# A change to a kernel

A Trainium2 kernel in raw Bass. Each change is traced through the code before it is run; then its result is given, and at the end why.

## The inputs

From the reference program:

~~~python
D_MODEL = 1024
BATCH = 1
SEQ = 256
DEPTH = 2
HEAD_DIM = 64
Q_BLOCK = 128
ROPE_THETA = 10000.0
NORM_EPS = 1e-6
A_HEADS = 8
A_KV_HEADS = 2
IDX_HEADS = 4
IDX_DIM = 64
DSA_TOPK = 256
B_HEADS = 8
B_KV_HEADS = 2
SWA_WINDOW = 128
C_HEADS = 8
C_KV_HEADS = 2
CMP_STRIDE = 16
CMP_LEN = 2 * CMP_STRIDE
CMP_HIDDEN = 128
SLC_BLOCK = 64
SLC_TOPN = 16
NSA_WINDOW = 512
D_HEADS = 8
Q_LORA = 256
KV_LORA = 128
NOPE_DIM = 64
ROPE_DIM = 32
V_DIM = 64
N_EVEN = (DEPTH + 1) // 2
N_ODD = DEPTH // 2
AB_SPLITS = (A_HEADS * HEAD_DIM, A_KV_HEADS * HEAD_DIM, A_KV_HEADS * HEAD_DIM, IDX_HEADS * IDX_DIM, IDX_DIM, IDX_HEADS, A_HEADS * HEAD_DIM, B_HEADS * HEAD_DIM, B_KV_HEADS * HEAD_DIM, B_KV_HEADS * HEAD_DIM, B_HEADS * HEAD_DIM)
AB_COLS = sum(AB_SPLITS)
AB_WIDTH = (A_HEADS + B_HEADS) * HEAD_DIM
CD_SPLITS = (C_HEADS * HEAD_DIM,) + (C_KV_HEADS * HEAD_DIM,) * 6 + (C_HEADS * 3, C_HEADS * HEAD_DIM, Q_LORA, KV_LORA, ROPE_DIM, D_HEADS * V_DIM)
DEPTH_2 = 1
N_MOD = 6
def setup_inputs(seed=0):
    out = dict(first_inputs(seed))
    for name, value in second_inputs(seed + 1).items():
        if name != "x":
            out[name + "_2"] = value
    return out
def setup_inputs(seed=0):
    import zlib
    import numpy as np
    out = dict(_drawn_inputs(seed))
    spreads = {}
    factors = {'a_qk_norm': 8.0,
     'a_kidx_norm': 3.982,
     'b_qk_norm': 8.0,
     'b_sinks': 64.0,
     'cd_norm': 4.69,
     'c_q_norm': 8.0,
     'c_k_norm': 8.0,
     'c_cmp_pe': 4.367,
     'd_q_lat_norm': 8.0,
     'd_kv_lat_norm': 7.853,
     'd_nope_norm': 8.0,
     'd_rope_norm': 8.0,
     'norm1_g_2': 40.739,
     'lambda_q1_2': 8.0,
     'lambda_k1_2': 8.0,
     'lambda_q2_2': 3.318,
     'lambda_k2_2': 8.0,
     'subln_g_2': 200.0,
     'pool_scale_2': 4.389,
     'norm2_g_2': 24.718,
     'b_router_group_2': 44.443,
     'b_router_expert_2': 48.363,
     'final_g_2': 25.505}
    for name, (base, spread) in spreads.items():
        noise = np.random.default_rng([zlib.crc32(name.encode()), seed]).standard_normal(out[name].shape)
        drawn = base * np.exp(spread * noise) if base else spread * noise
        out[name] = jnp.asarray(drawn.astype(out[name].dtype))
    for name, factor in factors.items():
        out[name] = (out[name] * factor).astype(out[name].dtype)
    return out
~~~

## The kernel

This version passes the check below. Parts that the changes do not touch are left out, as marked.

~~~python
import math
from contextlib import ExitStack
import numpy as np
import concourse.bass as bass
from concourse import mybir
P = 128
D = 1024
SEQ = 256
NT = SEQ // P
KD = D // P
HD = 64
NEG = -1.0e30
# ... lines 13 to 27 left out
AB_WIDTHS = [452, 384, 512, 512, 512, 512]
AB_AT = [sum(AB_WIDTHS[:c]) for c in range(6)]
# ... lines 30 to 33 left out
CD_WIDTHS = [512, 440, 512, 256, 512, 512]
CD_AT = [sum(CD_WIDTHS[:c]) for c in range(6)]
# ... lines 36 to 41 left out
AB, AB_N = columns(AB_ORDER)
# ... lines 43 to 58 left out
UNITS = ([("B", g, t) for t in range(NT) for g in range(2)] + [("A", g, t) for t in range(NT) for g in range(2)],
# ... lines 60 to 62 left out
ALL_UNITS = [u for part in UNITS for u in part]
U0 = [0, 8, 16, 20, 24]
def build(nc, x, ab_w, ab_out_w, cd_w, cmp_w1, cmp_w2, uq_w, ukv_w, cd_out_w, ada_w, ada_b, in_w, pool_mt, pool_w,
# ... lines 66 to 69 left out
    with ctx:
        def sb(name, shape, dt=F32):
            return ctx.enter_context(nc.sbuf_tensor(name, shape, dt))
# ... lines 73 to 88 left out
        def upto(name, n):
            return sem(name), before_stage.get(name, 0) + n
        def sem(name):
            name = stage_of.get(name, name)
            if name not in made:
                made[name] = ctx.enter_context(nc.semaphore("s_" + name))
            return made[name]
# ... lines 96 to 98 left out
        Y = sb("Y", [P, NT, AB_N])
# ... lines 100 to 102 left out
        PTB = sb("PTB", [P, 2, 2, 512])
# ... lines 104 to 115 left out
        rc = sb("rc", [P, 24 * 4])
        sk = sb("sk", [P, 24 * 4])
        top8 = sb("top8", [P, 8])
        tmp = sb("tmp", [P, 512])
# ... lines 120 to 130 left out
        banks = ctx.enter_context(nc.psum_tensor("banks", [P, 8, 512], F32))
        bank = [banks[:, i, :] for i in range(8)]
# ... lines 133 to 136 left out
        extra = sb("extra", [P, D])
# ... lines 138 to 145 left out
        scrB = PTB[:, :, :, :].rearrange("p a b n -> p (a b n)")
# ... lines 147 to 150 left out
        yacc = [Y[:, t, D:2 * D] for t in range(NT)]
        hid, sig = [QT[:, 4 * i:4 * i + 4, :] for i in range(2)]
        def ada_acc(c):
# ... lines 154 to 160 stand in the diff
        XG = part(0, 1024, KD)
        GX = part(1024, 1024)[:, 0, :]
# ... lines 163 to 173 left out
        def add_cols(tag, w, total, some=None, k=KD):
            for c in range(*(some or (0, -(-total // 512)))):
                n = min(512, total - 512 * c)
                chunks.append((f"{tag}{c}", [(0, k * n, k, rows(w, k)[:, :, 512 * c:512 * c + n])],
                               (f"{tag}_mm", 2 * c + 2)))
        def add_piece(tag, w, at, widths, c):
            n = widths[c]
            chunks.append((f"{tag}{c}", [(0, KD * n, KD, rows(w, KD)[:, :, at[c]:at[c] + n])], (f"{tag}_mm", 2 * c + 2)))
        def add_ada(lo, hi):
# ... lines 183 to 208 stand in the diff
        index = {c[0]: i for i, c in enumerate(chunks)}
        NFRONT = len(chunks)
# ... lines 211 to 229 left out
        def index_relu(t, odd):
            K = P * (t + 1)
            a = 3584 + 512 * t + 2 * K * odd
            return mod_flat[:, a:a + 2 * K].rearrange("p (h k) -> p h k", h=2)
        def expert_weight(e, s, j):
            if isinstance(e, int) and e == 2 and j == 0:
                halves = [PB[:, :, :].rearrange("p a n -> p (a n)"), PTB[:, :, :, :].rearrange("p a b n -> p (a b n)")]
# ... lines 237 to 241 left out
        def expert_landed(eng, e, s, i, j):
            if isinstance(e, int) and e == 2 and j < 2:
                eng.wait_ge(*upto(f"ahead{j}", (32, 16)[j]))
# ... lines 245 to 267 left out
        def gathered_landed(eng, q, s, j):
# ... lines 269 to 274 left out
            ahead = {(2, 0): ("ahead0", 32), (2, 1): ("ahead1", 16), (2, 2): ("ahead2", 48), (3, 0): ("ahead3", 32)}
            if (e, j) in ahead:
                eng.wait_ge(*upto(*ahead[e, j]))
# ... lines 278 to 280 left out
        def score_of(u, h):
            kind, g, t = ALL_UNITS[u]
            K = SEQ if (t or kind == "E") else P
            return bank[2 * (u % 2) + h // 2][:, (h % 2) * K:(h % 2 + 1) * K]
        @block.sync
        def _(sp):
# ... lines 287 to 292 left out
            for i, (name, parts, _) in enumerate(chunks):
# ... lines 294 to 308 left out
                if name == "win0":
                    sp.wait_ge(*upto("pv", U0[3]))
# ... lines 311 to 318 left out
            for j in range(6):
                if j == 4:
                    sp.wait_ge(*upto("pT", U0[4]))
                    sp.wait_ge(*upto("pv", U0[4]))
# ... lines 323 to 330 left out
            sp.dma_start(mod_flat[:, D:5 * D].rearrange("p (k n) -> p k n", k=KD), srcs[1](2)).then_inc(sem("ahead1"), 16)
# ... lines 332 to 358 left out
            with sp.If(crowded == 0):
# ... lines 360 to 362 left out
                sp.dma_start(SMB[:, KD:KD + D].unsqueeze(1), down2[:, 2:3, :]).then_inc(sem("ahead2"), 16)
# ... lines 364 to 419 left out
        def _(act):
            def sumsq(src, dst, name, scratch):
                act.activation(scratch, src, ACT.Square, accum_out=dst).then_inc(sem(name), 1)
            def turned_rows(tag, t, col=None):
                act.wait_ge(*upto(tag + "_T", 2 * t + 1))
                ts = slice(t * P, (t + 1) * P)
                if col is None:
                    act.activation(hT[:, 0:4, ts], bank[4 + 2 * t][:, :].rearrange("p (k n) -> p k n", k=4), ACT.Copy)\
                       .then_inc(sem(tag + "_Ta"), 1)
                    return
                a = SM[col][0]
                for k in range(4):
                    ins = act.activation(hT[:, k, ts], bank[4 + 2 * t][:, k * P:(k + 1) * P], ACT.Copy,
                                         scale=SMB[:, a + k:a + k + 1])
                ins.then_inc(sem(tag + "_Ta"), 1)
            def evac_cols(tag, total, own=None):
                for c in range(-(-total // 512)):
                    n = min(512, total - 512 * c)
                    act.wait_ge(*upto(tag + "_mm", 2 * c + 1))
                    act.activation(Y[:, 0, 512 * c:512 * c + n], bank[(2 * c) % 4][:, 0:n], ACT.Copy)\
                       .then_inc(sem(tag + "_Pa"), 1)
                    if own is not None and c >= own:
                        act.wait_ge(*upto(tag + "_Pv", c))
                        act.wait_ge(*upto(tag + "_mm", 2 * c + 2))
                        act.activation(Y[:, 1, 512 * c:512 * c + n], bank[(2 * c + 1) % 4][:, 0:n], ACT.Copy)\
                           .then_inc(sem(tag + "_Pv"), 1)
                    yield c
            def squares_of_x(name, t):
                sumsq(X[:, t, :], st[:, t:t + 1], name + "_ss", Y[:, t, D:2 * D])
            exps = [0]
            def exp_unit(u):
                kind, g, t = ALL_UNITS[u]
                K = SEQ if (t or kind == "E") else P
# ... lines 453 to 455 left out
                scale = 96 ** -0.5 if kind == "D" else 0.125
                for h in range(4):
                    act.activation(PB[:, u % 2, h * K:(h + 1) * K], score_of(u, h), ACT.Exp,
# ... lines 459 to 462 left out
            def evac_PT(u):
                nb = 1 if ALL_UNITS[u][2] == 0 and ALL_UNITS[u][0] != "E" else 2
# ... lines 465 to 471 stand in the diff
                early()
                exp_unit(lo + 1)
                for u in range(lo, hi):
                    evac_PT(u)
                    if u + 2 < hi:
                        exp_unit(u + 2)
                    after(u)
# ... lines 479 to 482 left out
            for t in range(NT):
                turned_rows("abx", t, "ab_col")
            act.wait_ge(*upto("ld_s", 16))
            act.activation(cs[:, 1, :], small("c_col"), ACT.Silu).then_inc(sem("c_e"), 1)
            def take(tag, at, widths, c, t, b, how=ACT.Copy):
# ... lines 488 to 490 left out
            def take_ab(c, t, how=ACT.Copy):
                take("abin", AB_AT, AB_WIDTHS, c, t, t, how)
# ... lines 493 to 509 left out
            act.activation(QT[:, 10:12, :], bank[4][:, :], ACT.Copy).then_inc(sem("abi_Ta"), 1)
            act.wait_ge(*upto("abi_T", 2))
            act.activation(QT[:, 12, :], bank[5][:, 0:256], ACT.Copy).then_inc(sem("abi_Ta"), 1)
# ... lines 513 to 521 left out
            act.activation(QT[:, 8:10, :], bank[4][:, :], ACT.Copy).then_inc(sem("abB_Ta"), 1)
            for i in range(2):
                act.wait_ge(*upto("abB_T", 2 + i))
                act.activation(QT[:, 4 + 2 * i:6 + 2 * i, :], bank[5 + i][:, :], ACT.Copy).then_inc(sem("abB_Ta"), 1)
# ... lines 526 to 528 left out
            for i in range(2):
                act.wait_ge(*upto("abA_T", 1 + i))
                act.activation(QT[:, 2 * i:2 * i + 2, :], bank[2 + i][:, :], ACT.Copy).then_inc(sem("abA_Ta"), 1)
# ... lines 532 to 558 left out
            act.activation(tmp[:, 0:128], bank[5][:, 0:128], ACT.Copy).then_inc(sem("cmp_c"), 1)
# ... lines 560 to 570 left out
            for half in range(2):
                act.wait_ge(*upto("ukv_mm", half + 1))
                b3 = bank[2 + half][:, :].rearrange("p (h d) -> p h d", h=4)
                act.activation(Dk[:, 0, :].rearrange("p (h d) -> p h d", h=8)[:, 4 * half:4 * half + 4, 0:64],
                               b3[:, :, 0:64], ACT.Copy).then_inc(sem("d_a"), 1)
                act.activation(Dv[:, 0, 256 * half:256 * half + 256].rearrange("p (h d) -> p h d", h=4),
                               b3[:, :, 64:128], ACT.Copy).then_inc(sem("d_a"), 1)
# ... lines 578 to 580 left out
            act.activation(Dq[0][:, 0:512], bank[7][:, :], ACT.Copy).then_inc(sem("d_a"), 1)
            act.wait_ge(*upto("uq_mm", 2))
            for t in range(NT):
                act.activation(Dq[t][:, 512:768], bank[2][:, 256 * t:256 * t + 256], ACT.Copy).then_inc(sem("d_a"), 1)
# ... lines 585 to 596 left out
            act.activation(QT[:, 4:6, :], bank[4][:, :], ACT.Copy).then_inc(sem("cdc_Ta"), 1)
            act.wait_ge(*upto("cdc_T", 3))
            act.activation(QT[:, 2:4, :], bank[7][:, :], ACT.Copy).then_inc(sem("cdc_Ta"), 1)
# ... lines 600 to 609 left out
            def turned_compressed():
                for t in range(NT):
                    act.wait_ge(*upto("c_T", t + 1))
                    act.activation(scrB[:, P * t:P * t + P], bank[4 + t][:, 0:P], ACT.Copy).then_inc(sem("c_Ta"), 1)
# ... lines 614 to 636 left out
            for j in range(0, 4, 2):
                act.wait_ge(*upto("eq_T", j + 1))
                act.activation(QT[:, 2 * j:2 * j + 2, :], bank[4 + j % 4][:, :], ACT.Copy).then_inc(sem("eq_Ta"), 1)
            def heads_squared(t):
                act.wait_ge(*upto("post", U0[3] + 2 * t + 2))
# ... lines 642 to 662 left out
            def take_tokens(q, half):
                act.wait_ge(*upto("g_x", 2 * q + half + 3))
                act.wait_ge(*upto("g_gu", 4 * q))
                act.activation(XG[:, 4 * half:4 * half + 4, :],
                               bank[3 * half][:, :].rearrange("p (k n) -> p k n", k=4), ACT.Copy).then_inc(sem("g_xc"), 1)
# ... lines 668 to 672 left out
            def take_hidden(e):
# ... lines 674 to 676 left out
                act.activation(HG, hidden_psum(e // 4)[:, 0:128], ACT.Copy).then_inc(sem("g_hc"), 1)
            act.wait_ge(*upto("g_x", 1))
            act.activation(GX[:, 0:512], bank[0][:, :], ACT.Copy).then_inc(sem("g_rowa"), 1)
# ... lines 680 to 702 left out
        def _(v):
# ... lines 704 to 707 left out
            def link(ins, name="dve"):
                go(ins, name)
                v.wait_ge(*upto(name, count[name]))
# ... lines 711 to 719 left out
            def turned_rows(tag, t, col=None):
                v.wait_ge(*upto(tag + "_T", 2 * t + 2))
                dst = hT[:, 4:8, t * P:(t + 1) * P]
                src = bank[5 + 2 * t][:, :].rearrange("p (k n) -> p k n", k=4)
                if col is None:
                    go(v.tensor_copy(dst, src), tag + "_Tv")
                else:
                    a = SM[col][0]
                    go(v.tensor_tensor(dst, src, bc_dim(SMB[:, a + 4:a + 8], 4, P), ALU.mult), tag + "_Tv")
            def evac_cols(tag, total, cs_):
                for c in cs_:
                    n = min(512, total - 512 * c)
                    v.wait_ge(*upto(tag + "_mm", 2 * c + 2))
                    go(v.tensor_copy(Y[:, 1, 512 * c:512 * c + n], bank[(2 * c + 1) % 4][:, 0:n]), tag + "_Pv")
# ... lines 734 to 767 left out
            def heads(ap, n, d=HD):
                return ap.rearrange("p (h d) -> p h d", h=n)
            def bc_heads(ap, n, d=HD, rws=P):
                return ap.unsqueeze(1).to_broadcast([rws, n, d])
            def bc_dim(ap, n, d=HD, rws=P):
                return ap.unsqueeze(2).to_broadcast([rws, n, d])
# ... lines 774 to 785 left out
            def max_unit(u):
                kind, g, t = ALL_UNITS[u]
                K = SEQ if (t or kind == "E") else P
                v.wait_ge(*upto("score", u + 1))
                o = slice(4 * u, 4 * u + 4)
                scale = 96 ** -0.5 if kind == "D" else 0.125
                b = 2 * (u % 2)
                link(v.tensor_reduce(mx[:, o].rearrange("p (g r) -> p g r", g=2),
                                     banks[:, b:b + 2, 0:2 * K].rearrange("p g (r k) -> p g r k", r=2), AX.X, ALU.max))
# ... lines 795 to 803 left out
            def post(u):
                kind, g, t = ALL_UNITS[u]
# ... lines 806 to 811 left out
                link(v.reciprocal(rc[:, o], sm[:, o]))
                if kind in "SW":
                    j = 1 if kind == "S" else 2
                    gt = gates[:, t, :].rearrange("p (g r j) -> p g r j", g=2, j=3)[:, :, 2 * g:2 * g + 2, j]
                    rg = rc[:, o].rearrange("p (g r) -> p g r", g=2)
                    link(v.tensor_tensor(rg, rg, gt, ALU.mult))
                if kind == "E":
# ... lines 819 to 829 stand in the diff
                    return
                got = tmp[:, 0:256].rearrange("p (g n) -> p g n", g=2)
                def both(a):
                    return Y[:, t, a:a + 512].rearrange("p (g n) -> p g n", g=2)[:, :, 128 * g:128 * g + 128]
                if kind in "AB":
                    z = both(AB["za" if kind == "A" else "zb"])
                    link(v.tensor_tensor(z, z, got, ALU.mult), "post")
                elif kind == "S":
                    link(v.tensor_tensor(both(0), both(0), got, ALU.add), "post")
                else:
                    link(v.tensor_tensor(both(0), both(0), got, ALU.add))
                    z = both(CD["zc"])
                    link(v.tensor_tensor(z, z, both(0), ALU.mult), "post")
            def attention(part, between=None, after=lambda u: None, early=lambda: None):
                lo, hi = U0[part], U0[part + 1]
                max_unit(lo)
                max_unit(lo + 1)
                early()
                for u in range(lo, hi):
                    if u + 2 < hi:
                        max_unit(u + 2)
                    if between is not None:
                        between(u)
                    post(u)
                    after(u)
            def weigh(c, ks=range(KD)):
                if ks[0] == 0:
                    arrived(v, f"ada{c}")
                    if c > 1:
                        v.wait_ge(*upto("ada_s", c - 1))
                w = weights(f"ada{c}")[:, :].rearrange("p (k n) -> p k n", k=KD)
                acc = ada_acc(c)
                for k in ks:
                    by = cs[:, 1, k:k + 1]
                    if k == 0:
                        ins = v.tensor_scalar(acc, w[:, k, :], by, None, ALU.mult)
                    else:
                        ins = v.scalar_tensor_tensor(out=acc, in0=w[:, k, :], scalar=by, in1=acc, op0=ALU.mult, op1=ALU.add)
                    link(ins, "ada_mm" if k == KD - 1 else "dve")
            def ada(c):
                v.wait_ge(*upto("ada_s", c + 1))
                v.wait_ge(*upto("ld_b", 16 if c < 7 else 32 if c < 10 else 48))
                cols = mod_flat[:, 512 * c:512 * c + 512]
                link(v.tensor_tensor(cols, cols, ada_bank(c)[:, :], ALU.add), "ada_v")
            def expert_rows(u):
                if u == U0[3]:
                    arrived(v, "pool")
                    link(v.scalar_tensor_tensor(out=MOD[:, 4, :], in0=MOD[:, 4, :], scalar=1.0,
                                                in1=weights("pool")[:, 2560:2560 + D], op0=ALU.add, op1=ALU.mult),
# ... lines 879 to 952 left out
            def sliding_keys(t):
                v.wait_ge(*upto("ab_sq", 3 + t))
                a = 32 * t + 3
                link(v.tensor_reduce(st[:, a:a + 2], heads(scrA[:, 256 + P * t:384 + P * t], 2), AX.X, ALU.add))
                means(2, 1.0 / HD, a=a)
                evacuated(1, t)
                z = Y[:, t, AB["kb"]:AB["kb"] + 128]
                rooted_heads(z, 2, a, ((0, 2, 3),))
                rope(heads(z, 2), 2, tab("cos64", t, 64), tab("sin64", t, 64), 64,
                     heads(extra[:, P * t:P * t + P], 2), heads(extra[:, 256 + P * t:384 + P * t], 2), "ab_k")
            def queries(c, t):
                v.wait_ge(*upto("ab_sq", 2 * c + t + 1))
                a, at = 32 * t + (5, 13)[c - 2], (1024, 0)[c - 2] + 512 * t
                link(v.tensor_reduce(st[:, a:a + 8], heads(scrA[:, at:at + 512], 8), AX.X, ALU.add))
                means(8, 1.0 / HD, a=a)
                evacuated(c, t)
                z = Y[:, t, AB_AT[c]:AB_AT[c] + 512]
                rooted_heads(z, 8, a, ((0, 8, (1, 0)[c - 2]),))
                rope(heads(z, 8), 8, tab("cos64", t, 64), tab("sin64", t, 64), 64,
                     heads(scrB[:, 512 * t:512 * t + 512], 8), heads(scrB[:, 1024 + 512 * t:1536 + 512 * t], 8),
# ... lines 973 to 975 left out
            def index_sum(t):
                K, wi, work = P * (t + 1), Y[:, t, AB["wi"]:AB["wi"] + 4], index_scores(t)
# ... lines 978 to 984 left out
                link(v.tensor_tensor(work[:, K - P:K], work[:, K - P:K], const("causal"), ALU.add))
            def choose_keys(t):
                index_sum(t)
                K, work = P * (t + 1), index_scores(t)
# ... lines 989 to 992 left out
                link(v.tensor_tensor(work[:, K - P:K], work[:, K - P:K], const("causal"), ALU.add))
                link(v.tensor_copy(dmask[:, t, 0:K], work), "dmask")
# ... lines 995 to 1002 left out
                queries(3, t)
            choose_keys(1)
# ... lines 1005 to 1012 stand in the diff
                if n == 0:
                    weigh(2)
                elif n == 1:
                    ada(1)
                    weigh(3)
                elif n == 2:
                    ada(2)
                elif n == 3:
                    weigh(4, range(0, 4))
                elif n == 4:
                    ada(3)
                elif n == 6:
                    weigh(4, range(4, 8))
# ... lines 1026 to 1033 stand in the diff
                     for half in range(2)]
            go(v.memset(cmp_x[1][:, :, 15, :], 0.0), "cmp_in")
            v.wait_ge(*upto("cda_T", 1))
            for half in range(2):
                for g in range(2):
                    n = 16 - half
# ... lines 1040 to 1046 stand in the diff
                link(v.tensor_reduce(s0[:, 3:7], heads(scrA[:, 256 * t:256 * t + 256], 4), AX.X, ALU.add))
                for i, n in enumerate((256, 128, 32)):
                    go(v.tensor_scalar(m0[:, i:i + 1], s0[:, i:i + 1], 1.0 / n, EPS, ALU.mult, ALU.add), "dve")
# ... lines 1050 to 1056 left out
            def rope_keys(t):
                r0, z = rs[:, 8 * t:8 * t + 8], Y[:, t, CD["ks"]:CD["ks"] + 256]
                link(v.tensor_tensor(heads(z, 4), heads(z, 4), bc_dim(r0[:, 3:7], 4), ALU.mult))
                for i in range(2):
                    half, g = heads(z[:, 128 * i:128 * i + 128], 2), small("gain_cd")[:, 64 * i + 64:64 * i + 128]
# ... lines 1062 to 1067 left out
                rope(heads(z, 4), 4, tab("cos64", t, 64), tab("sin64", t, 64), 64,
                     heads(scrB[:, 1536:1792], 4), heads(scrB[:, 1792:2048], 4), None)
                go(v.tensor_copy(heads(Dk[:, t, :], 8)[:, :, 64:96], bc_heads(kr, 8, 32)), "cd_ksw")
# ... lines 1071 to 1080 left out
            def query_sums(t):
                v.wait_ge(*upto("qc_sq", t + 1))
                a = 16 + 8 * t
                link(v.tensor_reduce(st[:, a:a + 8], heads(scrA[:, 1024 + 512 * t:1536 + 512 * t], 8), AX.X, ALU.add))
                means(8, 1.0 / HD, a=a)
            def rope_queries(t):
                rooted()
                v.wait_ge(*upto("cdin_Pv" if t else "cdin_Pa", 3))
                z = heads(Y[:, t, CD["qc0"]:CD["qc0"] + 512], 8)
                link(v.tensor_tensor(z, z, bc_dim(rs[:, 16 + 8 * t:24 + 8 * t], 8), ALU.mult))
                link(v.tensor_tensor(z, z, bc_heads(small("gain_cd")[:, 0:64], 8), ALU.mult))
                rope(z, 8, tab("cos64", t, 64), tab("sin64", t, 64), 64,
                     heads(qt_flat[:, 3584:4096], 8), heads(qt_flat[:, 3072:3584], 8), "cd_qc")
# ... lines 1094 to 1133 left out
            def compressed_shift(t):
                s0 = st[:, 24 * t:24 * t + 24]
                v.wait_ge(*upto("c_score", t + 1))
                pc = tmp[:, 128 * t:128 * t + 128].rearrange("p (h n) -> p h n", h=8)
# ... lines 1138 to 1144 left out
                link(v.tensor_tensor(pc[:, :, 0:N_CMP], pc[:, :, 0:N_CMP], bc_dim(s0[:, 0:8], 8, N_CMP), ALU.subtract), "c_shift")
            def compressed_sums(t):
                s0 = st[:, 24 * t:24 * t + 24]
                pc = tmp[:, 128 * t:128 * t + 128].rearrange("p (h n) -> p h n", h=8)
# ... lines 1149 to 1157 left out
            def compressed_outputs():
                for t in range(NT):
                    compressed_sums(t)
                for t in range(NT):
                    v.wait_ge(*upto("c_pv", t + 1))
                    link(v.tensor_tensor(heads(Y[:, t, 0:512], 8), heads(bank[6 + t][:, :], 8),
                                         bc_dim(st[:, 24 * t + 16:24 * t + 24], 8), ALU.mult), "c_done")
# ... lines 1165 to 1168 left out
            attention(1, early=compressed_outputs)
            v.wait_ge(*upto("cd_z", NT))
# ... lines 1171 to 1179 stand in the diff
                link(v.tensor_tensor_reduce(tmp[:, 0:64], SMB[:, a + 128 * i:a + 128 * i + 64],
                                            SMB[:, a + 128 * i + 64:a + 128 * i + 128], 1.0, 0.0, ALU.mult, ALU.add,
# ... lines 1182 to 1185 left out
            arrived(v, "rows")
            link(v.scalar_tensor_tensor(out=MOD[:, 1, :], in0=MOD[:, 1, :], scalar=1.0, in1=weights("rows")[:, 0:D],
# ... lines 1188 to 1215 stand in the diff
            for g in range(4):
                v.wait_ge(*upto("pool_d", g + 1))
                go(v.tensor_copy(QT[:, 8 + g, :], bank[g][:, 0:SEQ]), "pool_dv")
            for t in range(NT):
                v.wait_ge(*upto("pool_y", t + 1))
                go(v.tensor_tensor(Y[:, t, 512:1024], bank[6 + t][:, :], small("pool_scale"), ALU.mult), "pool_yv")
            attention(3, last_during, expert_rows)
            turned_rows("em", 0)
            heads_normed(1)
            turned_rows("em", 1)
# ... lines 1226 to 1333 left out
            with v.If(crowded == 0):
# ... lines 1335 to 1346 left out
                for t in range(NT):
                    o = slice(2 * t, 2 * t + 1)
                    v.wait_ge(*upto("sum_ss", 2 * t + 2))
                    go(v.tensor_scalar(st2[:, t:t + 1], st[:, o], st[:, 2 * t + 1:2 * t + 2], D * EPS, ALU.add, ALU.add), "ms")
# ... lines 1351 to 1355 left out
            with v.Else():
# ... lines 1357 to 1364 left out
                for t in range(NT):
                    v.wait_ge(*upto("fin_ss", t + 1))
                    means(1, 1.0, a=t, eps=D * EPS)
# ... lines 1368 to 1371 left out
        def _(pe):
            def transposes(tag, srcs, before=lambda j: None):
                for j, pieces in enumerate(srcs):
                    before(j)
                    if j >= 4:
                        pe.wait_ge(*upto(tag + ("_Tv" if j % 2 else "_Ta"), (j - 4) // 2 + 1))
                    at = 0
                    for src in pieces:
                        n = 1
                        for s in src.shape[1:]:
                            n *= s
                        ins = pe.transpose(bank[4 + j % 4][0:n, at:at + P], src, ident)
                        at += P
                    ins.then_inc(sem(tag + "_T"), 1)
            def turn_rows(tag, base, t):
                for half in range(2):
                    for k in range(4):
# ... lines 1389 to 1394 stand in the diff
                for c in range(-(-total // 512)):
                    n = min(512, total - 512 * c)
                    if c > 0:
                        arrived(pe, f"{tag}{c}")
                    w = weights(f"{tag}{c}")[:, 0:KD * n].rearrange("p (k n) -> p k n", k=KD)
                    for t in range(NT):
                        j = 2 * c + t
                        if c == 0:
                            rows_ready(t)
                            arrived(pe, f"{tag}{c}")
                        if j >= 4:
                            pe.wait_ge(*upto(tag + ("_Pv" if t else "_Pa"), c - 1))
                        for k in range(KD):
                            ins = pe.matmul(bank[j % 4][:, 0:n], hT[:, k, t * P:(t + 1) * P], w[:, k, :],
                                            start=(k == 0), stop=(k == KD - 1))
                        ins.then_inc(sem(tag + "_mm"), 1)
                        beside(j)
            def normed_rows(name, tag, chunk=None):
                def ready(t):
                    pe.wait_ge(*upto(name + "_xn", t + 1))
# ... lines 1415 to 1420 stand in the diff
                K = SEQ if (t or kind == "E") else P
                if u >= 2:
                    pe.wait_ge(*upto("exp", 4 * (u - 1)))
                ts = slice(t * P, (t + 1) * P)
                for h in (0, 2, 1, 3):
                    dst = score_of(u, h)
                    if kind == "D":
                        lhs, rhs = QT[0:96, 4 * g + h, ts], QT[0:96, 8 + 4 * g + h, 0:K]
                    elif kind == "E":
                        r = slice(64 * (h // 2), 64 * (h // 2) + 64)
                        lhs, rhs = QT[r, 2 * g + h % 2, ts], QT[r, 4 + 2 * g + h % 2, 0:K]
                    else:
                        q, k = {"A": (0, 8), "B": (4, 9), "S": (0, 4), "W": (0, 5)}[kind]
                        r = slice(64 * (h // 2), 64 * (h // 2) + 64)
                        lhs, rhs = QT[r, q + 2 * g + h % 2, ts], QT[r, k, 0:K]
                    ins = pe.matmul(dst, lhs, rhs, start=(h % 2 == 0 or kind == "E"), stop=(kind == "E"))
                if kind == "A":
                    pe.wait_ge(*upto("dmask", t + 1))
                for i in range(2 if kind != "E" else 0):
                    dst = bank[2 * (u % 2) + i][:, 0:2 * K].rearrange("p (r k) -> p r k", r=2)
                    if kind == "A":
                        mask = dmask[:, t, 0:K]
                    elif kind == "B" and t == 1:
                        mask = bandcaus[:, :]
                    else:
                        dst, mask = dst[:, :, K - P:K], bandcaus[:, P:2 * P]
                    ins = pe.matmul(dst, identb[:, :], mask.unsqueeze(1).to_broadcast([P, 2, mask.shape[1]]),
                                    start=False, stop=True)
                ins.then_inc(sem("score"), 1)
            def value(kind, g, h, kb):
                if kind in "AB":
                    a = AB["va" if kind == "A" else "vb"] + 64 * (h // 2)
                    return Y[:, kb, a:a + 64]
                if kind in "SW":
                    a = CD["vs" if kind == "S" else "vw"] + 64 * (h // 2)
                    return Y[:, kb, a:a + 64]
                if kind == "D":
                    a = 64 * (4 * g + h)
# ... lines 1459 to 1497 stand in the diff
                    pe.wait_ge(*upto("ada_v", c))
                pe.matmul(ada_bank(c)[:, :], share[:, :], ada_acc(c), start=True, stop=True).then_inc(sem("ada_s"), 1)
            def ada_sums(of):
                def beside(j):
                    if j in of:
                        ada_sum(of[j])
                return beside
# ... lines 1505 to 1524 left out
            def project_ab(c, t):
                project_piece("abin", AB_WIDTHS, c, t, t)
            pe.wait_ge(*upto("ld_id", 16))
            ab_rows = normed_rows("ab", "abx")
# ... lines 1529 to 1537 left out
            turn_into(5, [tmp[:, P * t:P * t + P] for t in range(NT)], "abi_T")
            project_ab(2, 1)
            pe.wait_ge(*upto("abi_Ta", 2))
            for t in range(NT):
                K = P * (t + 1)
                for h in range(4):
                    r = slice(64 * (h % 2), 64 * (h % 2) + 64)
                    ins = pe.matmul(bank[(2, 6)[t] + h % 2][:, (h // 2) * SEQ:(h // 2) * SEQ + K],
                                    QT[r, 10 + h // 2, t * P:(t + 1) * P], QT[r, 12, 0:K], start=True, stop=True)
# ... lines 1547 to 1550 left out
            turn_into(4, tr(AB["ka"]) + tr(AB["kb"]), "abB_T")
# ... lines 1552 to 1563 left out
            pe.wait_ge(*upto("abA_Ta", 2))
            pe.wait_ge(*upto("masks", 3))
# ... lines 1566 to 1578 stand in the diff
            for t in range(NT):
                cd_rows(t)
                project_cd(0, t, t)
# ... lines 1582 to 1592 stand in the diff
            cin = [scrB[:, 1024 * half:1024 * half + 512].rearrange("p (n l) -> p n l", l=16) for half in range(2)]
            for l in range(0, 32, 2):
# ... lines 1595 to 1603 left out
            pe.matmul(bank[6][:, 0:64], tmp[:, 0:128], const("fold"), start=True, stop=True).then_inc(sem("cmp_t"), 1)
# ... lines 1605 to 1613 left out
                pe.matmul(bank[6][0:N_CMP, 64 + 64 * g:128 + 64 * g], hcT[:, 16 * g:16 * g + N_CMP], lat[:, 2560:2624],
                          start=True, stop=True)
# ... lines 1616 to 1622 stand in the diff
                              lat[:, 1536 + 512 * half:2048 + 512 * half], start=True, stop=True)\
                      .then_inc(sem("ukv_mm"), 1)
# ... lines 1625 to 1657 left out
            def compressed():
                pe.wait_ge(*upto("vc_own", 1))
                for t in range(NT):
                    pe.wait_ge(*upto("c_exp", t + 1))
                    pe.transpose(bank[4 + t][:, 0:P], tmp[:, P * t:P * t + P], ident).then_inc(sem("c_T"), 1)
# ... lines 1663 to 1666 left out
            def output_gate(u):
                n = u - U0[1]
# ... lines 1669 to 1677 left out
            attention(1, fill=output_gate, early=compressed)
            heads96 = [[src[t][:, 96 * h:96 * h + 96] for t in range(NT)] for src in (Dq, (Dk[:, 0, :], Dk[:, 1, :])) for h in range(8)]
            pe.wait_ge(*upto("d_scr", 2))
            transposes("dq", [sum(heads96[2 * i:2 * i + 2], []) for i in range(8)],
# ... lines 1682 to 1693 stand in the diff
            arrived(pe, "pool")
            pe.wait_ge(*upto("win_Pa", 4))
            pe.wait_ge(*upto("win_Pv", 4))
            pool_c = weights("pool")
            pmt = pool_c[:, 0:2048].rearrange("p (a n) -> p a n", a=8)
# ... lines 1699 to 1711 left out
            attention(3)
            def third_outputs(t):
                if t == 1:
# ... lines 1715 to 1720 stand in the diff
                rows_ready(t)
                pe.wait_ge(*upto("ld_r", 16))
# ... lines 1723 to 1760 left out
            def gather(q, half):
# ... lines 1762 to 1764 left out
                for k in range(4):
                    for t in range(NT):
                        ins = pe.matmul(bank[3 * half][:, P * k:P * k + P], Y[:, t, 4 * half + k:D:KD], SEL[:, t, :],
# ... lines 1768 to 1888 left out
def shape_constants():
# ... lines 1890 to 1919 left out
    for g, w in enumerate((2, 4, 8, 16)):
        left = w // 2
        full = np.zeros((SEQ, SEQ))
        for p in range(SEQ):
            lo, hi = max(p - left, 0), min(p + w - left, SEQ)
# ... lines 1925 to 1973 left out
~~~

## The check

Each version is built for the chip and then run in the instruction-level simulator with its race detector on. The run must end, and the outputs must be finite and agree with the reference within bounds. A version can fail by a data race, a semaphore race, a deadlock, NaN or inf, wrong values, a read of memory that it has not written, or a refusal by the build. The simulator fills memory that was never written with NaN and refuses most reads of bytes that still belong to an earlier tile. The race detector takes semaphore waits and drains, with what follows from them, as order. Queue order serves between TensorE's matmuls and transposes, except in the row-tile case below; on another engine it does not order a compute instruction's write after an earlier compute instruction's read, whatever the distance. It also counts as data races, when nothing orders them, two engines on one PSUM bank and 32-partition quadrant, reads included; two matmuls from different row tiles of one tiling mode into one bank and quadrant; and two Pool instructions in which different Q7 cores both read or both write the same 16 partitions, the cores being counted from each operand's start partition. A wait on an engine's compute instruction covers its earlier compute instructions. Most reads of SBUF or PSUM bytes last written under another tensor's name are refused, padding included.

## Change 1, to the kernel above

~~~diff
--- before.py
+++ after.py
@@ -154,7 +154,11 @@
             a = 512 * ((c + 1) % 2)
             return extra[:, a:a + 512]
         def ada_bank(c):
-            return bank[3] if c in (4, 5, 6) else bank[7]
+            return bank[3] if c in (4, 5) else bank[7]
+        def turned_bank(u):
+            return 2 * (u % 2) if u + 1 in U0 else 4
+        def value_bank(u):
+            return bank[7] if u + 1 in (U0[1], U0[3], U0[4]) else bank[6]
         qt_flat = QT[:, :, :].rearrange("p a n -> p (a n)")
         def part(a, n, k=1):
             return qt_flat[:, a:a + n].rearrange("p (k n) -> p k n", k=k)
@@ -183,26 +187,35 @@
             for c in range(lo, hi):
                 chunks.append((f"ada{c}", [(0, SLOT, KD, rows(ada_w, KD)[:, :, 512 * c:512 * c + 512])],
                                ("ada_mm", c + 1)))
+        def add_ab(c):
+            add_piece("abin", ab_w, AB_AT, AB_WIDTHS, c)
+        def add_cd(c):
+            add_piece("cdin", cd_w, CD_AT, CD_WIDTHS, c)
         for c in range(6):
-            add_piece("abin", ab_w, AB_AT, AB_WIDTHS, c)
+            add_ab(c)
         add_ada(0, 1)
-        add_cols("about", ab_out_w, D)
-        add_ada(1, 7)
-        for c in range(3):
-            add_piece("cdin", cd_w, CD_AT, CD_WIDTHS, c)
+        add_cols("about", ab_out_w, D, (0, 1))
+        add_ada(1, 4)
+        add_cols("about", ab_out_w, D, (1, 2))
+        add_cd(0)
+        add_cd(1)
+        add_ada(4, 5)
         chunks.append(("cmpw", [(0, SLOT, 32, cmp_w1)], ("cmp_hid", 1)))
+        add_ada(5, 6)
+        add_cd(2)
         chunks.append(("lat", [(0, 1536, 2, rows(uq_w, 2)), (1536, 1024, 1, rows(ukv_w, 1)),
                                (2560, 128, 2, cmp_w2)], ("uq_mm", 3)))
         for c in range(3, 6):
-            add_piece("cdin", cd_w, CD_AT, CD_WIDTHS, c)
+            add_cd(c)
         chunks.append(("scratch", [], ("dq_T", 8)))
         add_cols("cdout", cd_out_w, D)
-        add_ada(7, 8)
+        add_ada(6, 8)
         chunks.append(("rows", [(0, D, 1, norm_rows[:, 0:1]), (D, D, 1, norm_rows[:, 2:3])], ("final_row", 1)))
-        add_ada(8, 10)
+        add_ada(8, 9)
         add_cols("win", in_w, 2048, (0, 2))
-        add_ada(10, 12)
+        add_ada(9, 11)
         add_cols("win", in_w, 2048, (2, 4))
+        add_ada(11, 12)
         chunks.append(("pool", [(0, 2048, 8, pool_mt), (2048, 512, 4, pool_w), (2560, D, 1, norm_rows[:, 1:2])],
                        ("G_rows", 2)))
         add_cols("wout", out_w, D)
@@ -465,7 +478,8 @@
                 act.wait_ge(*upto("pT", u + 1))
                 if u >= 2:
                     act.wait_ge(*upto("pv", u - 1))
-                act.activation(PTB[:, u % 2, 0:nb, :], banks[:, 4:4 + nb, :], ACT.Copy).then_inc(sem("ptA"), 1)
+                b = turned_bank(u)
+                act.activation(PTB[:, u % 2, 0:nb, :], banks[:, b:b + nb, :], ACT.Copy).then_inc(sem("ptA"), 1)
             def attention(part, after=lambda u: None, early=lambda: None):
                 lo, hi = U0[part], U0[part + 1]
                 exp_unit(lo)
@@ -819,11 +833,11 @@
                     link(v.tensor_scalar(rc[:, 4 * u + 2:4 * u + 4], rc[:, 4 * u + 2:4 * u + 4], lam[:, 5:6], None, ALU.mult))
                 v.wait_ge(*upto("pv", u + 1))
                 if kind == "E":
-                    link(v.tensor_tensor(heads(tmp[:, :], 4, 128), heads(bank[6][:, :], 4, 128),
+                    link(v.tensor_tensor(heads(tmp[:, :], 4, 128), heads(value_bank(u)[:, :], 4, 128),
                                          bc_dim(rc[:, o], 4, 128), ALU.mult))
                     link(v.tensor_tensor(Y[:, t, 256 * g:256 * g + 256], tmp[:, 0:256], tmp[:, 256:512], ALU.add), "post")
                     return
-                link(v.tensor_tensor(heads(tmp[:, 0:256], 4), heads(bank[6][:, 0:256], 4), bc_dim(rc[:, o], 4), ALU.mult))
+                link(v.tensor_tensor(heads(tmp[:, 0:256], 4), heads(value_bank(u)[:, 0:256], 4), bc_dim(rc[:, o], 4), ALU.mult))
                 if kind == "D":
                     z = Y[:, t, CD["zd"] + 256 * g:CD["zd"] + 256 * g + 256]
                     link(v.tensor_tensor(z, z, tmp[:, 0:256], ALU.mult), "post")
@@ -1005,8 +1019,7 @@
             weigh(0)
             evacuated(5, 0)
             evacuated(5, 1)
-            attention(0, after=lambda u: ada(0) if u == 4 else None)
-            turned_rows("abm", 0)
+            attention(0, lambda u: turned_rows("abm", 0) if u == U0[1] - 1 else None, lambda u: ada(0) if u == 4 else None)
             weigh(1)
             turned_rows("abm", 1)
             def beside_first(n):
@@ -1026,8 +1039,6 @@
             add_and_norm("about", "cd", "cdx", col="cd_col", beside=beside_first)
             weigh(5)
             ada(4)
-            weigh(6)
-            ada(5)
             pe = small("pe")
             cin = bank[4][:, :].rearrange("p (g n l) -> p g n l", g=2, l=16)
             cmp_x = [scrB[:, 1024 * half:1024 * half + 512].rearrange("p (g n l) -> p g n l", g=2, l=16)
@@ -1040,7 +1051,7 @@
                     go(v.tensor_tensor(cmp_x[half][:, g, 0:n, :], cin[:, g, half:16, :],
                                        pe[:, 16 * half:16 * half + 16].unsqueeze(1).to_broadcast([P, n, 16]), ALU.add),
                        "cmp_in")
-            ada(6)
+            ada(5)
             for t in range(NT):
                 v.wait_ge(*upto("cd_sq", t + 1))
                 s0, m0 = st[:, 8 * t:8 * t + 8], st2[:, 8 * t:8 * t + 8]
@@ -1171,9 +1182,8 @@
             for j in range(1, 8, 2):
                 v.wait_ge(*upto("dq_T", j + 1))
                 go(v.tensor_copy(QT[0:96, 2 * j:2 * j + 2, :], bank[4 + j % 4][0:96, :]), "dq_Tv")
-            attention(2)
-            turned_rows("cdm", 0)
-            weigh(7)
+            attention(2, lambda u: turned_rows("cdm", 0) if u == U0[3] - 1 else None)
+            weigh(6)
             turned_rows("cdm", 1)
             a = SM["lambdas"][0]
             for i in range(2):
@@ -1188,28 +1198,33 @@
                                         op0=ALU.add, op1=ALU.mult), "G_rows")
             def beside_second(n):
                 if n == 0:
-                    weigh(8)
+                    weigh(7)
                 elif n == 1:
+                    ada(6)
+                elif n == 2:
                     ada(7)
-                    weigh(9)
-                elif n == 2:
-                    ada(8)
-                elif n == 4:
-                    ada(9)
+                elif n == 3:
+                    weigh(8, range(0, 4))
+                elif n == 6:
+                    weigh(8, range(4, 8))
             add_and_norm("cdout", "e1", "e1x", rows_=(1, 0), beside=beside_second)
             link(v.tensor_scalar(MOD[:, 0, :], weights("rows")[:, D:2 * D], math.sqrt(D), None, ALU.mult), "final_row")
+            weigh(9)
+            evac_cols("win", 2048, range(1))
+            ada(8)
             weigh(10)
+            evac_cols("win", 2048, range(1, 2))
+            ada(9)
             weigh(11)
-            evac_cols("win", 2048, range(1))
-            ada(10)
-            evac_cols("win", 2048, range(1, 2))
-            ada(11)
             for t in range(NT):
                 v.wait_ge(*upto("win_Pa" if t == 0 else "win_Pv", 2))
                 rope(heads(Y[:, t, 0:1024], 16)[:, :, 0:16], 16, tab("cosE", t, 16), tab("sinE", t, 16), 16,
                      heads(scrA[:, 0:256], 16), heads(scrB[:, 0:256], 16), "e_rope")
                 v.wait_ge(*upto("e_rope", t + 1))
-            evac_cols("win", 2048, (2, 3))
+            evac_cols("win", 2048, range(2, 3))
+            ada(10)
+            evac_cols("win", 2048, range(3, 4))
+            ada(11)
             for j in range(1, 4, 2):
                 v.wait_ge(*upto("eq_T", j + 1))
                 go(v.tensor_copy(QT[:, 2 * j:2 * j + 2, :], bank[4 + j % 4][:, :]), "eq_Tv")
@@ -1389,6 +1404,7 @@
                         a = base + 4 * half + k
                         ins = pe.transpose(bank[4 + 2 * t + half][:, k * P:(k + 1) * P], Y[:, t, a:base + D:KD], ident)
                     ins.then_inc(sem(tag + "_T"), 1)
+            def rows_copied(tag, t):
                 pe.wait_ge(*upto(tag + "_Ta", t + 1))
                 pe.wait_ge(*upto(tag + "_Tv", t + 1))
             def project(tag, total, rows_ready, beside=lambda j: None):
@@ -1415,6 +1431,7 @@
                     if t == 1 and chunk is not None:
                         pe.wait_ge(*upto("ada_v", chunk + 1))
                     turn_rows(tag, 0, t)
+                    rows_copied(tag, t)
                 return ready
             def score_unit(u):
                 kind, g, t = ALL_UNITS[u]
@@ -1459,39 +1476,50 @@
                     return Dv[:, kb, a:a + 64]
                 a = 1024 + 128 * (2 * g + h % 2)
                 return Y[:, kb, a:a + 128]
-            def finish_unit(u, hi, fill=lambda u: None):
+            def turn_unit(u):
                 kind, g, t = ALL_UNITS[u]
                 nb = 2 if (t or kind == "E") else 1
-                K = nb * P
+                K, b = nb * P, turned_bank(u)
                 pe.wait_ge(*upto("exp", 4 * u + 4))
-                if u > 0:
+                if u > 0 and b == 4:
                     pe.wait_ge(*upto("ptA", u))
                 for kb in range(nb):
                     for h in range(4):
-                        ins = pe.transpose(bank[4 + kb][:, h * P:(h + 1) * P],
+                        ins = pe.transpose(bank[b + kb][:, h * P:(h + 1) * P],
                                            PB[:, u % 2, h * K + kb * P:h * K + kb * P + P], ident)
                 ins.then_inc(sem("pT"), 1)
-                if u + 2 < hi:
-                    score_unit(u + 2)
-                if u == U0[3]:
-                    pe.wait_ge(*upto("pool_yv", 2))
-                fill(u)
+            def unit_values(u):
+                kind, g, t = ALL_UNITS[u]
+                nb = 2 if (t or kind == "E") else 1
                 pe.wait_ge(*upto("ptA", u + 1))
+                if u + 1 == U0[1]:
+                    pe.wait_ge(*upto("ada_v", 1))
                 if u > 0:
-                    pe.wait_ge(*upto("post", u))
+                    pe.wait_ge(*upto("post", u - 1 if u + 1 in (U0[1], U0[3], U0[4]) else u))
                 dv = 128 if kind == "E" else 64
                 for h in range(4):
                     for kb in range(nb):
-                        ins = pe.matmul(bank[6][:, h * dv:(h + 1) * dv], PTB[:, u % 2, kb, h * P:(h + 1) * P],
+                        ins = pe.matmul(value_bank(u)[:, h * dv:(h + 1) * dv], PTB[:, u % 2, kb, h * P:(h + 1) * P],
                                         value(kind, g, h, kb), start=(kb == 0), stop=(kb == nb - 1))
                 ins.then_inc(sem("pv"), 1)
-            def attention(part, fill=lambda u: None, early=lambda: None):
+            def attention(part, fill=lambda u: None, early=lambda: None, ahead=lambda: None):
                 lo, hi = U0[part], U0[part + 1]
                 score_unit(lo)
                 score_unit(lo + 1)
                 early()
                 for u in range(lo, hi):
-                    finish_unit(u, hi, fill)
+                    if u < hi - 1:
+                        turn_unit(u)
+                    if u + 2 < hi:
+                        score_unit(u + 2)
+                    if u == U0[3]:
+                        pe.wait_ge(*upto("pool_yv", 2))
+                    fill(u)
+                    if u == hi - 2:
+                        turn_unit(hi - 1)
+                    if u == hi - 1:
+                        ahead()
+                    unit_values(u)
             def ada_sum(c):
                 pe.wait_ge(*upto("ada_mm", c + 1))
                 if c > 0:
@@ -1566,13 +1594,15 @@
             pe.wait_ge(*upto("share", 1))
             pe.wait_ge(*upto("abin_Pa", 6))
             pe.wait_ge(*upto("abin_Pv", 6))
-            attention(0, fill=lambda u: ada_sum(0) if u == 3 else None)
             def first_outputs(t):
-                if t == 1:
-                    pe.wait_ge(*upto("ada_v", 1))
                 pe.wait_ge(*upto("post", 6 + 2 * t))
                 turn_rows("abm", AB["za"], t)
-            project("about", D, first_outputs, ada_sums({1: 1, 2: 2, 3: 3}))
+            def first_ready(t):
+                if t == 1:
+                    first_outputs(1)
+                rows_copied("abm", t)
+            attention(0, fill=lambda u: ada_sum(0) if u == 3 else None, ahead=lambda: first_outputs(0))
+            project("about", D, first_ready, ada_sums({1: 1, 2: 2, 3: 3}))
             def project_cd(c, t, b, ks=range(KD)):
                 project_piece("cdin", CD_WIDTHS, c, t, b, ks)
             cd_rows = normed_rows("cd", "cdx", 3)
@@ -1582,11 +1612,10 @@
             pe.wait_ge(*upto("about_x", 4))
             ada_sum(4)
             project_cd(1, 0, 0)
-            ada_sum(5)
             pe.wait_ge(*upto("cdin_Pv", 1))
             turn_into(4, tr(CD["kc0"]) + tr(CD["kc1"]), "cda_T")
             project_cd(1, 1, 1)
-            ada_sum(6)
+            ada_sum(5)
             arrived(pe, "cmpw")
             pe.wait_ge(*upto("cmp_in", 5))
             w1 = weights("cmpw")[:, :].rearrange("p (l h) -> p l h", l=32)
@@ -1616,7 +1645,7 @@
             pe.matmul(bank[6][:, 192:256], hcT[:, 32:160], lat[:, 2624:2688], start=True, stop=True)\
               .then_inc(sem("cmp_out"), 1)
             pe.wait_ge(*upto("cdb_Tv", 3))
-            pe.wait_ge(*upto("ada_v", 7))
+            pe.wait_ge(*upto("ada_v", 6))
             for t in range(NT):
                 for half in range(2):
                     pe.matmul(bank[2 + 2 * t + half][:, :], QT[:, 8, t * P:(t + 1) * P],
@@ -1682,12 +1711,16 @@
                        lambda j: pe.wait_ge(*(upto("post", U0[2]) if j == 2 else upto("cdin_Pv", 6))) if j in (2, 3) else None)
             pe.wait_ge(*upto("dq_Ta", 4))
             pe.wait_ge(*upto("dq_Tv", 4))
-            attention(2)
             def second_outputs(t):
                 pe.wait_ge(*upto("post", U0[2] + 2 * t + 2))
                 turn_rows("cdm", CD["zc"], t)
-            project("cdout", D, second_outputs, ada_sums({1: 7, 2: 8, 3: 9}))
-            project("win", 2048, normed_rows("e1", "e1x", 9), ada_sums({1: 10, 3: 11}))
+            def second_ready(t):
+                if t == 1:
+                    second_outputs(1)
+                rows_copied("cdm", t)
+            attention(2, ahead=lambda: second_outputs(0))
+            project("cdout", D, second_ready, ada_sums({1: 6, 2: 7}))
+            project("win", 2048, normed_rows("e1", "e1x", 7), ada_sums({1: 8, 3: 9, 5: 10, 7: 11}))
             pe.wait_ge(*upto("e_rope", NT))
             kinds = [tr(128 * j) for j in range(8)]
             transposes("eq", [kinds[2 * i] + kinds[2 * i + 1] for i in range(4)])
@@ -1715,6 +1748,7 @@
                     pe.wait_ge(*upto("ada_v", 12))
                 pe.wait_ge(*upto("esub", t + 1))
                 turn_rows("em", 0, t)
+                rows_copied("em", t)
             project("wout", D, third_outputs)
             rows_ready = normed_rows("moe", "mx")
             for t in range(NT):
~~~

### Trace

1. The hunks in order:
- `ada_bank`: c=6 moves from bank 3 to bank 7. New `turned_bank` gives banks 2,3 for u=7,15,19,23, else 4,5. New `value_bank` gives bank 7 for u=7,19,23, else 6.
- Chunk list: `about`, `ada`, `cdin2` and `cmpw` are reordered.
- ACT `evac_PT` reads `turned_bank(u)`.
- DVE `post` reads `value_bank(u)`. `turned_rows("abm", 0)` and `turned_rows("cdm", 0)` move to `between` at u=7 and u=19.
- DVE `weigh`/`ada` 5 to 11 move later.
- PE: `rows_copied` is split from `turn_rows`; `finish_unit` becomes `turn_unit` and `unit_values`; `ahead` is added.
- PE: `ada_sums` maps and `ada_v` thresholds are renumbered (7 to 6, 10 to 8).

2. Do the last unit's transposes overwrite live scores? Scores of u=7 lie in banks 2,3. `turn_unit(7)` waits `exp` 32, so ACT has read all four heads, and those exponentials follow the maxima. Its target is banks 2,3. `evac_PT(7)` waits `pT` 8 and reads `banks[:, 2:4]`; `nb` is 2 since t=1. It waits `pv` 6, so units 0..5 have finished with PTB, and slot 1 was last read by unit 5. Later writers of banks 2,3 follow `unit_values(7)`, which waited `ptA` 8. Closed, and alike for 15, 19 and 23.

3. Does the earlier turn form a cycle? PE at u=6 issues turn 6, then turn 7, then waits `ptA` 7. ACT issued exp 7 after `evac_PT(5)`, so turn 7 needs nothing of unit 6's values. `evac_PT(6)` needs `pT` 7 and `pv` 5. No cycle.

4. Are banks 4,5 free for `ahead`? At u=7 PE runs `first_outputs(0)`: wait `post` 6, then transposes into banks 4,5. Their last content is turned unit 6; `unit_values(6)`, already issued, waited `ptA` 7. The `za`/`zb` columns of t=0 come from posts 0,1,4,5, all within 6. For `cdm`, `post` 18 and `ptA` 19 play these parts.

5. Does DVE's `between(7)` block? It waits `abm_T` 2, raised before `unit_values(7)`. `post(7)` follows and waits `pv` 8. PE's `unit_values(7)` waits `ptA` 8, `ada_v` 1 (after post 4) and `post` 6. None needs the hT copy. The hT write follows older PE readers through the wait on `abm_T`. The ACT half comes after its attention, in an unprinted call that the diff does not alter.

6. Bank 7 as value bank. At u=7 its earlier holder is ada 0, whose DVE read is covered by `ada_v` 1. At u=19 it is `dq` transposes 3 and 7, covered by `dq_Tv` 4. At u=23 it is `pool_y`, covered by `pool_yv` 2 at u=20. Unit 15 keeps bank 6 with `post` 15. `first_outputs(1)` writes banks 6,7 after `post` 8, which covers both value reads. `second_outputs(1)` waits `post` 20. For `em` t=1, `esub` 2 follows the t=1 outputs. Closed.

7. Is `rows_copied` missing anywhere? It appears in `normed_rows`, `first_ready`, `second_ready` and `third_outputs`, each before the matmuls that read hT. Each `ahead` caller gets its wait for t=0 in the project call.

8. Ada counts, first half. `ada_sum(5)` waits `ada_mm` 6 (`weigh(5)`, before `ada(4)` on DVE) and `ada_v` 5. `ada(5)` waits `ada_s` 6. The `ukv` matmuls into bank 3 wait `ada_v` 6, exactly ada 5. Closed.

9. Second half. `weigh(6)` waits `ada_s` 5. Beside j=1, `ada_sum(6)` writes bank 7 after `rows_copied("cdm", 1)`. Beside j=2, `ada_sum(7)` waits `ada_mm` 8 (n=0) and `ada_v` 7 (n=1). `normed_rows(..., 7)` waits `ada_v` 8 before banks 6,7. In `win`, sums 8,9,10,11 at j=1,3,5,7 need `ada_mm` 9..12 and `ada_v` 8..11. DVE gives `weigh(9)`, evac 0, `ada(8)`, `weigh(10)`, evac 1, `ada(9)`, `weigh(11)`, ropes, evac 2, `ada(10)`, evac 3, `ada(11)`. PE j=3 needs no evacuation, and j=4,5 need only evac 0. Each sum finds its producer earlier on DVE. Accumulators alternate 512,0,512,..., with `ada_s` c-1 guarding reuse. No cycle.

10. Chunk ring: could a load wait on a later consumer? New indices: ada0 6, about0 7, ada1-3 8-10, about1 11, cdin0 12, cdin1 13, ada4 14, cmpw 15, ada5 16, cdin2 17, lat 18, cdin3-5 19-21, scratch 22, cdout 23,24, ada6 25, ada7 26, rows 27, ada8 28. The slot count is left out. With three slots `rows` would need `cdout_mm` 4, which is behind `ada_sum(7)` and so `weigh(7)`, itself behind `arrived(v, "rows")`: a hang. With four, `rows` needs `cdout_mm` 2, which is reachable. With five it needs cdin-side work behind scratch, also reachable.

11. Which count fits the old order? Dq is filled after `ukv_mm`, before cdin3 to 5 are all used, and looks to lie at least partly in the `scratch` chunk. Old scratch was index 23. Three slots would put it on cdin3, still unused; five on cmpw, finished. So five is plausible and three is not. In the new order five puts scratch on cdin2, and the likely PE order has cdin2's matmuls before `ukv`. The exact lines are left out.

12. Remaining five-slot checks: ada4 needs ada2, ada5 needs about1, lat needs cdin1 (`cdin_mm` 4), ada8 needs cdout0, ada10 needs `final_row`, ada11 needs win1 (`win_mm` 4). All are signalled before the consumer waits. The chunk total is unchanged, so `NFRONT` and the expert slots stay.

13. Is the n=6 half of `weigh(8)` reached? `add_and_norm` is left out, but the first call uses n=6 through the same `beside` parameter, and its second half raises `ada_mm`. The rows variant is assumed to count alike.

14. Forecast: no printed line yields a fault. The riskiest new access is `unit_values(7)` writing bank 7 beside ada 0; `pe.wait_ge(*upto("ada_v", 1))` closes it. What remains is a hang or race through the unprinted ring depth or scratch placement; a pass is expected.

Verdict before the run: it passes the check (chance of passing: 77 in 100).

### Result

The version failed with a data race.

~~~text
PsumBankConflict: PSUM bank conflict (core 0): DVE READ(banks) and the earlier PE WRITE(banks) both use PSUM bank 7, partitions 0-31, and nothing orders them: the earlier instruction is PE instruction #969 and engine DVE is only synchronized with PE instructions through #953.
Prior Instruction I-4319 :  PE Matmult out=[dt.float32@banks_set+3968:[[4096, 128], [1, 128]]] in=[dt.float32@C_set:[[1224, 128], [1, 128]], dt.float32@Y_set+3780:[[5768, 128], [1, 128]]] start_tensor_calc=True stop_tensor_calc=True is_transpose=True tile_size=(128, 128) tile_position=(0, 0)  update:S[s_all_T]++1
Current Instruction I-2439 : DVE TensorTensor wait:S[s_ld_b]>=48 out=[dt.float32@MOD_set+5632:[[6144, 128], [1, 512]]] in=[dt.float32@MOD_set+5632:[[6144, 128], [1, 512]], dt.float32@banks_set+3584:[[4096, 128], [1, 512]]] op=AluOpType.add  update:S[s_ada_v]++1
~~~

## Trying a fix

The reader waits `ld_b` 48, raises `ada_v` and works on `MOD` from 5632 = 512 * 11: it is `ada(11)`, reading bank 7 at 3584. The writer raises `s_all_T`; it transposes `Y` from 3780 = 2884 + 128 * 7 into 3968 = 3584 + 384, the last piece of `eq` transposition j=3. `transposes` waits for nothing at j below 4, so `e_rope` alone ordered it. Formerly `ada(11)` preceded the ropes, so `e_rope` covered its read; the change moved `ada(11)` behind `evac_cols("win", 2048, range(3, 4))`, after them. A repair must hold the bank 7 transposes until `ada_v` 12. Moving `ada(11)` back before the ropes would undo the late sum, so the wait belongs on PE at j=3; j=0 to 2 use banks 4 to 6, where no ada sum lies.

~~~diff
--- before.py
+++ after.py
@@ -1724,5 +1724,6 @@
             pe.wait_ge(*upto("e_rope", NT))
             kinds = [tr(128 * j) for j in range(8)]
-            transposes("eq", [kinds[2 * i] + kinds[2 * i + 1] for i in range(4)])
+            transposes("eq", [kinds[2 * i] + kinds[2 * i + 1] for i in range(4)],
+                       lambda j: pe.wait_ge(*upto("ada_v", 12)) if j == 3 else None)
             arrived(pe, "pool")
             pe.wait_ge(*upto("win_Pa", 4))
~~~

`ada_v` 12 is raised by the very read that raced, so bank 7 is closed. PE has already issued `ada_sum(11)` beside j=7 of `win`, and DVE reaches `ada(11)` before it waits for any `eq_T`, so no cycle arises. The later pool outputs in bank 7 follow in PE order. The remaining risk is a second fault hidden behind this one in left-out lines, such as a chunk or a later bank holder; a pass is more likely. Chance of passing: 85 in 100.

The patched version passed the check.

The run confirms the patch under the check; it was not run on a chip. It cures the fault. `eq` step j=3, and the PE work behind it, gives up its overlap with `ada(11)`; sum 11 stays beside j=7. The try's "would undo the late sum" is false: `ada(10)` and `ada(11)` before the ropes would leave that sum in place and hold the ropes back. No other printed place needs the same wait.

## Why change 1 failed

The deciding rule is that two engines on one PSUM bank and quadrant need order between them, as the check and the Trainium skill's PSUM page state. Before the change, `e_rope` NT gave it, since `ada(11)` stood before the ropes. A chip is exposed too: the transposes can replace the sum before DVE adds it, or collide with the read, which that page says raises an error and corrupts reads (not run).

The trace in hindsight. Step 9 is where the question was missed. It followed "sums 8,9,10,11 at j=1,3,5,7" for accumulators, producers and cycles, and stopped at the sum. It did not ask which PE write enters bank 7 after `ada_sum(11)`, nor which wait orders that write after DVE's read. In `win`, each earlier sum is followed by another `ada_sum`, which waits `ada_v`; the last has no successor, and the first later `ada_v` 12 wait printed in the failing version stands in `third_outputs`.

Step 6 listed bank 7's holders only for the value units and the row turns after them, not for the `eq` transposes. Step 14's "no printed line yields a fault" was false, since the lines that decide this race are printed, and the access it named as riskiest was already closed. Two slips did not decide the case: step 1 says that `weigh` 5 moves later, but the diff leaves `weigh(5)` in its place; and in step 10, with five slots `rows` (27) would follow `scratch` (22), which is released by `dq_T` 8, not by cdin-side work. The patched version passed with one wait on `ada_v` 12 added, so the chunk order that steps 10 to 12 worried about held in the run.

To carry over. When a PSUM read is moved past a signal that another engine waits on, that signal no longer covers the read. Check that some other wait orders the next access to that bank by another engine after it, and check this after the last round of a loop too, where the loop's own successor wait is missing.
